# A change to a kernel

A Trainium2 kernel in raw Bass. Each change is traced through the code before it is run; then its result is given, and at the end why.

## The inputs

From the reference program:

~~~python
D_MODEL = 1024
BATCH = 1
SEQ = 512
DEPTH = 2
CTX_LEN = 256
GRID_W = 64
EPS = 1e-6
FOURIER_GROUPS = 4
FOURIER_GD = 64
FOURIER_W = FOURIER_GROUPS * FOURIER_GD
ATT_HEADS = 8
ATT_KV_HEADS = 2
ATT_GROUP = ATT_HEADS // ATT_KV_HEADS
HEAD_DIM = 64
ATT_W = ATT_HEADS * HEAD_DIM
ATT_KV_W = ATT_KV_HEADS * HEAD_DIM
HG_HEADS = 4
HG_DK = 64
HG_DV = 64
HG_W = HG_HEADS * HG_DK
MIX_W = FOURIER_W + ATT_W + HG_W
OFF_FOURIER = 0
OFF_Q = OFF_FOURIER + FOURIER_W
OFF_K = OFF_Q + ATT_W
OFF_V = OFF_K + ATT_KV_W
OFF_FF = OFF_V + ATT_KV_W
OFF_FB = OFF_FF + HG_W
OFF_I = OFF_FB + HG_W
OFF_HQ = OFF_I + HG_W
OFF_G = OFF_HQ + HG_W
PROJ_W = OFF_G + HG_W
D_FF = -(-8 * D_MODEL // (3 * 256)) * 256
ROPE_THETA = 10000.0
Q_BLOCK = 128
HG_CHUNK = 64
N_EVEN = (DEPTH + 1) // 2
N_ODD = DEPTH // 2
D_FF_2 = 2816
NORM_EPS = 1e-6
ATTN_HEADS = 8
ATTN_WIDTH = ATTN_HEADS * HEAD_DIM
ROT_DIM = HEAD_DIM // 4
ROPE_THETA_2 = 500000.0
MOBA_BLOCK = 256
MOBA_TOPK = 3
MOBA_Q_CHUNK = 32
def setup_inputs(seed=0):
    out = dict(first_inputs(seed))
    for name, value in second_inputs(seed + 1).items():
        if name != "x":
            out[name + "_2"] = value
    return out
def setup_inputs(seed=0):
    import zlib
    import numpy as np
    out = dict(_drawn_inputs(seed))
    spreads = {}
    factors = {'q_norm': 8.0,
     'k_norm': 8.0,
     'hg_norm': 4.688,
     'lru_gate_a_b_2': 39.458,
     'lru_gate_x_b_2': 8.0}
    for name, (base, spread) in spreads.items():
        noise = np.random.default_rng([zlib.crc32(name.encode()), seed]).standard_normal(out[name].shape)
        drawn = base * np.exp(spread * noise) if base else spread * noise
        out[name] = __import__('jax').numpy.asarray(drawn.astype(out[name].dtype))
    for name, factor in factors.items():
        out[name] = (out[name] * factor).astype(out[name].dtype)
    return out
~~~

## The kernel

This version passes the check below. Parts that the changes do not touch are left out, as marked.

~~~python
import numpy as np
import concourse.bass as bass
from concourse import mybir
F32 = mybir.dt.float32
F32R = mybir.dt.float32r
U8 = mybir.dt.uint8
ALU = mybir.AluOpType
ACT = mybir.ActivationFunctionType
AX_X = mybir.AxisListType.X
P = 128
D = 1024
NC = D // P
SEQ, CTX = 512, 256
TOK = SEQ + CTX
BANK = 512
DEPTH = 2
HD = 64
# ... lines 18 to 31 left out
    at, n = {}, 0
# ... lines 33 to 37 left out
        at[name] = n
# ... lines 39 to 42 left out
    at, n = {}, 0
# ... lines 44 to 53 left out
def ffn_stages(name):
    return [s for g, nk in enumerate(GROUPS[name]) for s in ((f"{name}.up{g}", nk), (f"{name}.down{g}", 4))]
FIRST, N_PANELS = panel_starts()
FOUR = FIRST["ff1.down2"]
SEVENS = {FIRST[up] + i: (up, i) for up in SEVEN for i in range(GROUPS[up[:-4]][int(up[-1])])}
def slot_of(n):
    if n < FOUR or FIRST["in0"] + 4 <= n < FIRST["out0"]:
        return n % 2
    return (n - FIRST["in0"]) % 4 if n < FIRST["out0"] else (n - FIRST["out0"]) % 4
def earlier_of(n):
    return max((q for q in range(n) if slot_of(q) == slot_of(n)), default=None)
def freed_by(n):
    n = earlier_of(n)
    if n not in SEVENS:
        return "panel", n
    up, i = SEVENS[n]
# ... lines 70 to 76 left out
def split_steps():
    at, n, wide = {}, 1, wide_starts()
    for i in range(N_PANELS):
        at[i] = []
# ... lines 81 to 95 left out
    first = FIRST["out0"]
    at["mo"] += [n for n in at[first] if n == first + 2]
    at[first] = [n for n in at[first] if n != first + 2]
    for first in late_starts():
        own = range(first, first + 4)
        at["late", first] = [n for i in own for n in at[i] if n not in own]
        for i in own:
            at[i] = [n for n in at[i] if n in own]
    return at
AT_PANELS = 14
HG_STEPS = [[2], [2, 0, 2, 1, 2, 1]]
LATE = ["ff1.down2"] + [name for l in range(DEPTH) for name in (f"a{l}.down2", f"out{l}", f"b{l}.down2")]
PARTS = [slice(0, SEQ // 2), slice(SEQ // 2, SEQ), slice(0, SEQ)]
WHOLE = 2
BEGUN = 6
SPLITS = split_steps()
ENTERED = entered_stages() | {0} | {FIRST[name] + p for name in ("ff0.up0", "wi1", "ff1.up0") for p in range(2)}
FACTORS = {"P1": (4, "B11"), "P2": (5, "B21"), "P6": (6, "t2"), "P5": (1, "t1"), "P3": (3, "B22"), "P7": (0, "t3"),
           "Q4": (2, "t4")}
def place(m):
# ... lines 116 to 121 stand in the diff
    return WHOLE if m < 4 else h
class Signal:
    def __init__(self, sem, by=1):
        self.sem, self.by, self.n, self.at, self.final = sem, by, 0, {}, False
    def up(self, instruction, *keys):
        instruction.then_inc(self.sem, self.by)
        self.n += self.by
        for key in keys:
            self.at[key] = self.n
    def mark(self, *keys):
        for key in keys:
            self.at[key] = self.n
    def __getitem__(self, key):
# ... lines 135 to 145 left out
def program(nc, xT, cvec, cols, panels, ada_panels, w_four, lru_gates, mats, rope1, rope2, dft_x, dft_c, masks,
# ... lines 147 to 149 left out
    block_summed = Signal(semaphore("block_summed"))
    matmul_done = Signal(semaphore("matmul_done"))
    panel_high = Signal(semaphore("panel_high"))
    panel_low = Signal(semaphore("panel_low"))
    scalar_wrote = Signal(semaphore("scalar_wrote"))
    vector_wrote = Signal(semaphore("vector_wrote"))
# ... lines 156 to 167 left out
    B, T, H, L, A, V, G = (block_summed, matmul_done, panel_high, panel_low, scalar_wrote, vector_wrote,
                           gpsimd_wrote)
    signals = [B, T, H, L, A, V, G, const_landed, cvec_landed, table_landed, heads_landed, out_landed]
# ... lines 171 to 184 left out
    WH = [keep.take(f"WH{s}", [P, NC, 2 * P], F32R) for s in range(2)]
    WL = [keep.take(f"WL{s}", [P, NC, 2 * P], F32R) for s in range(2)]
# ... lines 187 to 196 left out
    for s in (2, 3):
        top = Shelf(base + 219 * 1024 - 256 - (4 - s) * 2 * 4 * PANEL)
        WH.append(top.take(f"WH{s}", [P, NC, 2 * P], F32R))
        WL.append(top.take(f"WL{s}", [P, NC, 2 * P], F32R))
    eps = keep.take("eps", [P, 1])
    one = keep.take("one", [P, 1])
# ... lines 203 to 208 left out
    PS = nc.psum_tensor("PS", [P, 8, BANK], F32).__enter__()
    ONES, EYE, BO, RQ, D0, D1, R0, R1, R2, DC, DS = (M[:, j, :] for j in range(11))
    first = -(-keep.at // 256) * 256
    shelf = Shelf(first)
    ring_start = [shelf.take(f"ada_start{s}", [P, NC, 2 * P]) for s in range(6)]
    mix1 = []
    for l in range(DEPTH):
        shelf = Shelf(first if l == 0 else base + 219 * 1024 - 256 - UN * TOK * 4)
        b = {"U": shelf.take(f"U_{l}", [P, UN, TOK])}
        top = shelf.at if l == 0 else first
# ... lines 219 to 271 left out
    def seven_buffers(name, at, n, order, lower_left):
        shelf, half, b = Shelf(at), n // 2, {}
# ... lines 274 to 280 left out
        low, high, lo, hi = slice(0, NC // 2), slice(NC // 2, NC), slice(0, half), slice(half, n)
# ... lines 282 to 297 left out
    YS = [shelf.take(f"YS{s}", [P, SEQ]) for s in range(2)]
# ... lines 299 to 301 left out
    for l in range(DEPTH):
# ... lines 303 to 309 left out
        more = (4, 8)[l]
        low, high = Shelf(second), Shelf(second + 4 * tile)
# ... lines 312 to 337 left out
    def emit(te, ac, ve, gp, sp):
# ... lines 339 to 341 left out
        def wait_bank(b):
            if b in emptied:
                signal, key = emptied[b]
                te.wait_ge(*signal[key])
# ... lines 346 to 356 left out
        def sp_panels():
            for n in range(N_PANELS):
# ... lines 359 to 363 left out
                if n >= 2:
                    sp.wait_ge(*L[n - 2])
# ... lines 366 to 377 left out
        def hgrn_steps(l):
            n = 0
            for u, count in enumerate(HG_STEPS[l]):
                yield u - 1, list(range(n, n + count))
# ... lines 382 to 386 left out
        def sp_hgrn_panels(l):
# ... lines 388 to 392 left out
            for q in range(2 * sum(HG_STEPS[l])):
                s, h = q % len(pieces), q % 2
                if q >= len(pieces):
                    sp.wait_ge(*T[(name, "half", q - len(pieces))])
# ... lines 397 to 399 left out
        def ac_split(n):
            s = slot_of(n)
# ... lines 402 to 404 left out
            H.up(ac.activation(WH[s].rearrange("p k n -> p (k n)"), raw[:, n % 2, :], ACT.Copy), n)
        def ve_split(n):
            s = slot_of(n)
            ve.wait_ge(*H[n])
            L.up(ve.tensor_tensor(WL[s].rearrange("p k n -> p (k n)"), raw[:, n % 2, :],
                                  WH[s].bitcast(F32).rearrange("p k n -> p (k n)"), ALU.subtract), n)
        def te_gemm(name, n, nk, XH, XL, ctx, ready, evac, beside=None, start=0):
            p0 = FIRST[name]
            for p in range(start, n):
                s = slot_of(p0 + p)
                te.wait_ge(*L[p0 + p])
                for j in range(2):
                    if beside:
                        beside(p, j)
                    m = 2 * p + j
                    wait_bank(j)
                    if ctx:
                        wait_bank(2 + j)
                    for k in range(nk):
                        if m == 0:
                            ready(k)
                        for q, (w, x) in enumerate(((WH, XH), (WH, XL), (WL, XH))):
                            st, end = k == 0 and q == 0, k == nk - 1 and q == 2
                            lhsT = w[s][:, k, j * P:(j + 1) * P]
                            t = te.matmul(PS[:, j, :], lhsT, x[:, k, 0:SEQ], start=st, stop=end)
                            if ctx:
                                t = te.matmul(PS[:, 2 + j, 0:CTX], lhsT, x[:, k, SEQ:TOK], start=st, stop=end)
                    B.up(t, (name, m))
                    if j == 1:
                        B.mark(("panel", p0 + p))
# ... lines 435 to 440 stand in the diff
                beside(k)
                ready(k)
                for j in range(2):
                    if k == 0:
                        te.wait_ge(*L[p0])
                        wait_bank(j)
                        wait_bank(2 + j)
                    for q, (w, x) in enumerate(((WH, XH), (WH, XL), (WL, XH))):
                        st, end = k == 0 and q == 0, k == NC - 1 and q == 2
                        lhsT = w[0][:, k, j * P:(j + 1) * P]
                        te.matmul(PS[:, j, :], lhsT, x[:, k, 0:SEQ], start=st, stop=end)
                        t = te.matmul(PS[:, 2 + j, 0:CTX], lhsT, x[:, k, SEQ:TOK], start=st, stop=end)
                    if k == NC - 1:
                        B.up(t, (name, j))
                        evac(j, j)
            B.mark(("panel", p0))
        def te_product(to, s, j, k, XH, XL, cols, last, first=0):
            for q, (w, x) in enumerate(((WH, XH), (WH, XL), (WL, XH))):
                t = te.matmul(PS[:, to, cols], w[s][:, k, j * P:(j + 1) * P], x(k)[:, cols],
                              start=k == first and q == 0, stop=k == last and q == 2)
            return t
        def te_wide(name, stage, n, XH, XL, evac, before, place, beside=None):
            p0 = FIRST[name]
            def opened(m):
                te.wait_ge(*L[p0 + m // 2])
                wait_bank(place(m))
            def closed(t, m):
                B.up(t, (name, m))
                if m % 2:
                    B.mark(("panel", p0 + m // 2))
                evac(m, place(m))
            for k in range(NC):
# ... lines 473 to 477 left out
                for m in range(4):
                    if k == 0:
                        opened(m)
                    te_product(place(m), slot_of(p0 + m // 2), m % 2, k, XH, XL, PARTS[0], NC - 1)
            for m in (4, 5):
                opened(m)
                for k in range(NC):
                    te_product(place(m), slot_of(p0 + m // 2), m % 2, k, XH, XL, PARTS[0], NC - 1)
            for k in range(NC):
# ... lines 487 to 489 left out
                for m in range(6):
                    t = te_product(place(m), slot_of(p0 + m // 2), m % 2, k, XH, XL, PARTS[1], NC - 1)
# ... lines 492 to 494 left out
            for m in range(6, 2 * n):
# ... lines 496 to 498 left out
                for k in range(NC):
                    t = te_product(place(m), slot_of(p0 + m // 2), m % 2, k, XH, XL, PARTS[WHOLE], NC - 1)
# ... lines 501 to 503 left out
        def te_late(name, nk, XH, XL, ready, evac, before, begun=0, lead=2):
            p0 = FIRST[name]
            def products(m, h, ks):
                first = first_k(m)
                if ks[0] == first:
                    te.wait_ge(*L[p0 + m // 2])
                    wait_bank(late_bank(m, h))
                for k in ks:
                    if m == 0:
                        ready(k)
                    t = te_product(late_bank(m, h), slot_of(p0 + m // 2), m % 2, k, XH, XL, PARTS[h], nk - 1, first)
                if ks[-1] == nk - 1:
                    B.up(t, (name, m, h))
                    if m % 2 and h:
                        B.mark(("panel", p0 + m // 2))
                    evac(m, h, late_bank(m, h))
# ... lines 520 to 559 left out
        def ac_gemm(name, n, evac, beside=None, taken=()):
# ... lines 561 to 570 left out
        def ve_gemm(name, n, evac, beside=None, taken=()):
# ... lines 572 to 627 left out
        def ve_normed(name, XH, XL, ctx, gain, shift, ahead=None, after=None, kept=False):
# ... lines 629 to 658 left out
        def ac_normed(name, XH, ctx, shift, free=None, store=None):
# ... lines 660 to 680 left out
        def ve_raw(name, XH, XL, c, ctx, gain):
            ve.wait_ge(*A[(name, "raw high", c)])
# ... lines 683 to 686 left out
        def te_raw(name, run, XH, XL, ctx, norm_ctx, evac):
            p0 = FIRST[run]
# ... lines 689 to 705 left out
            def panel(p, at, ready, done):
                s = slot_of(p0 + p)
                for k in range(NC):
                    ready(k)
                    for j in range(2):
                        if k == 0:
                            te.wait_ge(*L[p0 + p])
# ... lines 713 to 735 left out
            te.wait_ge(*L[p0])
            bias_parts()
            panel(0, 0, lambda k: te.wait_ge(*V[(name, "raw", k)]), raw_done)
            panel(1, 4, te_normed(name, True), lambda k, t: None)
        def ac_enter1(name, run, XH, norm_ctx, shift, store=None):
# ... lines 741 to 748 left out
        def ve_enter1(name, run, XH, XL, norm_ctx, gain, shift, kept=False):
# ... lines 750 to 768 left out
        def gp_ada(name, into, signal, panel, back=None):
# ... lines 770 to 772 left out
        def te_ada_parts(name, panel, ring, landed, m):
            te.wait_ge(*landed[(name, panel)])
# ... lines 775 to 780 left out
        def te_ada_sum(name, panel, AD, m, by):
            te.wait_ge(*by[(name, "parts", panel)])
# ... lines 783 to 788 left out
        def ac_ada_parts(name, panel, AD, m):
            ac.wait_ge(*T[(name, "parts", panel)])
# ... lines 791 to 794 left out
        def ve_ada_parts(name, panel, AD, m):
            ve.wait_ge(*T[(name, "parts", panel)])
# ... lines 797 to 800 left out
        def ve_ada_bias(name, panel, m, n=2):
            ve.wait_ge(*T[(name, "ada", panel)])
# ... lines 803 to 957 left out
        def te_project(l):
            b = mix1[l]
            for at, to, ctx in project_spans(l):
                name = run_of(l, at)
                def evac(m, to, name=name, ctx=ctx, raw=l and at == 0):
                    bank(to, *((V, name, "raw", m) if raw and m < 2 else (A, name, "x", m)))
                    if ctx:
                        bank(2 + to, V, name, "c", m)
                ready = te_normed(f"wi{l}", True) if at == 0 else (lambda k: None)
# ... lines 967 to 972 left out
        def ac_project(l):
# ... lines 974 to 978 left out
            for at, to, ctx in project_spans(l):
                name = run_of(l, at)
                def evac(m, j, name=name, at=at):
                    first = l and at == 0
                    if first and m < 2:
                        return
                    ac.wait_ge(*B[(name, m)])
                    A.up(ac.activation(b["U"][:, 2 * at + m, 0:SEQ], PS[:, 4 + j if first and m < 4 else j, :], ACT.Copy),
                         (name, "x", m))
                ac_gemm(name, to - at, evac, ac_ada("wi0", b) if l == 0 else None)
        def ve_project(l):
# ... lines 990 to 995 left out
            for at, to, ctx in project_spans(l):
                name = run_of(l, at)
                def evac(m, j, name=name, at=at, ctx=ctx):
                    u = b["U"][:, 2 * at + m, :]
                    if l and at == 0 and m < 2:
                        ve.wait_ge(*B[(name, m)])
                        V.up(ve.tensor_tensor(u[:, 0:SEQ], PS[:, j, :], RS[:, 0:SEQ], ALU.mult), (name, "raw", m))
                        ve.wait_ge(*V.now())
                        V.up(ve.tensor_scalar(u[:, 0:SEQ], u[:, 0:SEQ], shb[:, 2 * m:2 * m + 1], None, ALU.add))
                    if ctx:
                        ve.wait_ge(*B[(name, m)])
                        V.up(ve.tensor_copy(b["U"][:, 2 * at + m, SEQ:TOK], PS[:, 2 + j, 0:CTX]), (name, "c", m))
# ... lines 1008 to 1038 left out
        def te_rotate(name, rotate, src, N, step="rot"):
# ... lines 1040 to 1060 left out
        def ac_turned(name, dst, n):
            for j in range(n):
                ac.wait_ge(*T[(name, "turn", j)])
                A.up(ac.activation(dst(j), PS[:, 4 + j % 2, 0:P], ACT.Copy), (name, "turn", j))
        def rows(h):
            return slice(h * HD, (h + 1) * HD)
        def te_attend(name, b, tiles, Q, K, Vt, kv_ready, prep, panels=None, banks=range(4), between=None):
# ... lines 1068 to 1086 left out
            def turn(g, h):
                q0, k0, nk, dm = tiles[g % n]
                nkt, low = nk // P, nk // P // 2
# ... lines 1090 to 1153 left out
        def ac_attend(name, b, tiles, scale, other=None, panels=None):
# ... lines 1155 to 1168 left out
            def turn(g, h):
                q0, k0, nk, dm = tiles[g % n]
                half = nk // P // 2 * P
# ... lines 1172 to 1198 left out
        def ve_attend(name, b, tiles, dest, mask, scale, prep, other=None, panels=None):
# ... lines 1200 to 1219 left out
            def turn(g, h):
                q0, k0, nk, dm = tiles[g % n]
                half = nk // P // 2 * P
# ... lines 1223 to 1483 left out
        def halves(ap, h):
            return ap.rearrange("p f (b t) -> p f b t", t=2 * h)
# ... lines 1486 to 1536 left out
        def te_hgrn(l):
# ... lines 1538 to 1595 left out
            def increments(d):
# ... lines 1597 to 1599 left out
                for i, j in enumerate(visits(d)[:-1]):
                    for f in range(2):
                        at = (i % 4) * P + f * HD
                        for hh in range(2):
                            r = slice(hh * HD, (hh + 1) * HD)
                            cut = slice(f * P + hh * HD, f * P + (hh + 1) * HD)
# ... lines 1606 to 1611 left out
            def into(j, f, hh):
                to = 4 + 2 * f + j // 4
                first = (to, hh) not in opened
                opened.add((to, hh))
                return PS[hh * HD:(hh + 1) * HD, to, (j % 4) * P:(j % 4 + 1) * P], first
            def outputs():
# ... lines 1618 to 1621 left out
                for j in range(N // P):
                    for f in range(2):
                        for hh in range(2):
                            to, first = into(j, f, hh)
# ... lines 1626 to 1628 left out
            def state_outputs(d):
                te.wait_ge(*V[(name, "S", d)])
                te.wait_ge(*V[(name, "raised", UNITS - 2 + d)])
                for j in range(N // P):
                    i = visits(d).index(j)
                    for f in range(2):
                        for hh in range(2):
                            if i:
                                r = slice(hh * HD, (hh + 1) * HD)
                                to, first = into(j, f, hh)
# ... lines 1639 to 1700 left out
        def ac_hgrn(l):
# ... lines 1702 to 1715 left out
            def panel_parts(m, to):
                ac.wait_ge(*T[(name, "half", 2 * m + 1)])
# ... lines 1718 to 1765 left out
        def ve_hgrn(l):
# ... lines 1767 to 1776 left out
            for d in range(2):
                F = b["F"][d]
# ... lines 1779 to 1801 left out
            def raised(u):
# ... lines 1803 to 1810 left out
                ms = summed_at(l, u)
                if ms:
                    ve.wait_ge(*T[(name, "sum", ms[-1])])
                for i, m in enumerate(ms):
                    panel, at = hgrn_panel(l, m), 4 * i + (0 if l else BANK // 2)
# ... lines 1816 to 1892 left out
        def ve_square_sum(name, key, u, n, first=False):
# ... lines 1894 to 1907 left out
        def te_out1(l):
            b, name, ctx = mix1[l], f"wo{l}", l == 0
            N = TOK if ctx else SEQ
            def products(m, k):
                s, to, cut = slot_of(FIRST[name] + m // 2), out_bank(l, m), slice(m % 2 * P, (m % 2 + 1) * P)
                if k == 0:
                    te.wait_ge(*L[FIRST[name] + m // 2])
# ... lines 1915 to 1954 left out
        def ac_out1(l):
# ... lines 1956 to 1959 left out
            def evac(m, j):
                ac.wait_ge(*V[(name, "x", m)])
                if m >= 2:
                    ac.wait_ge(*V[(name, "square", m - 2, "added")])
                A.up(ac.activation(SQ[j][:, 0:n], X[:, m, 0:n], ACT.Square), (name, "square", m))
                ac_raw(f"ff{l}", ffn[f"ff{l}"]["XH"], m, l == 0, gain_of(l, SC_F))
# ... lines 1966 to 1970 left out
        def ve_out1(l):
# ... lines 1972 to 1975 left out
            def evac(m, j):
                ve_add_to_x(name, l, G_A, m, out_bank(l, m), l == 0)
                ve_square_sum(f"ff{l}", (name, "square", m), j, n)
                ve_raw(f"ff{l}", ffn[f"ff{l}"]["XH"], ffn[f"ff{l}"]["XL"], m, l == 0, gain_of(l, SC_F))
# ... lines 1980 to 1987 left out
        def ac_kept(name, b, half, shift):
            def store(c):
                k = c % (NC // 2)
                low, high = (b["F"][f"{c // (NC // 2) + 1}{j}"] for j in (1, 2))
# ... lines 1992 to 1998 left out
        def ve_token_sum(name, b, t):
            F, E = b["F"], b["TE"]
# ... lines 2001 to 2015 left out
        def te_seven(up, n, b, half):
            p0, name = FIRST[up], up[:-4]
            banks = {"P1": lambda i: 4 + i % 2, "P2": lambda i: i % 2, "P7": lambda i: 6 + i % 2}
            banks |= {"P6": banks["P1"], "P5": banks["P1"], "P3": banks["P1"], "Q4": banks["P7"]}
            def product(f, i):
                q, t = FACTORS[f]
                first = f in ("P1", "P2", "P7")
# ... lines 2023 to 2028 left out
            def rows_two(i):
                te.wait_ge(*V[(up, "A22 low", i)])
                te.wait_ge(*V[(up, "C22", i)])
                te.wait_ge(*V[(name, "t4", "L")])
                product("Q4", i)
                bank(6 + i % 2, V, up, "C21", i)
            def first_row(i):
                te.wait_ge(*L[p0 + i])
# ... lines 2037 to 2039 left out
            for t in ("t1", "t2", "t3"):
                te.wait_ge(*V[(name, t, "L")])
            for i in range(n):
                te.wait_ge(*V[(up, "A1 low", i)])
# ... lines 2044 to 2050 left out
                te.wait_ge(*V[(up, "a2 low", i)])
# ... lines 2052 to 2055 left out
                for f in ("P5", "P7") if i else ("P7", "P5"):
                    if f == "P5":
                        te.wait_ge(*V[(up, "a1 low", i)])
                        te.wait_ge(*A[(up, "s1", i)])
                    else:
                        te.wait_ge(*V[(up, "a3 low", i)])
# ... lines 2062 to 2074 left out
        def ac_seven(up, n, b, half, N):
            p0 = FIRST[up]
            for i in range(n):
                G_ = b["G"][i % 2]
                if i == 0:
                    ac.wait_ge(*B[freed_by(p0 + 1)])
# ... lines 2081 to 2122 left out
        def ac_seven_hidden(up, i, b):
            ac.wait_ge(*V[(up, "hidden", i)])
            A.up(ac.activation(b["HH"][:, i, :], b["G"][i % 2], ACT.Copy), (up, "HH", i))
        def ve_seven_sums(up, i):
# ... lines 2127 to 2130 left out
            else:
                ve.wait_ge(*V[(up, "a1 low", i - 1)])
# ... lines 2133 to 2135 left out
        def ve_seven_ahead(up, i):
            n = FIRST[up] + i
            ve.wait_ge(*A[(up, "A1 high", i)])
# ... lines 2139 to 2148 left out
        def ve_seven_a2(up, i):
            ve.wait_ge(*A[(up, "a2 high", i)])
            V.up(ve.tensor_tensor(SL[:, op(up, 6), :], SE[:, op(up, 6), :], SH[:, op(up, 6), :].bitcast(F32), ALU.subtract), (up, "a2 low", i))
        def ve_seven(up, n, b, half, N):
            p0, U = FIRST[up], b["U"]
            def low(f, q, src, i):
                ve.wait_ge(*A[(up, f"{f} high", i)])
                return ve.tensor_tensor(SL[:, op(up, q), :], src, SH[:, op(up, q), :].bitcast(F32), ALU.subtract)
            def lower_right(i):
                ve.wait_ge(*B[(up, "P7", i)])
                ve.wait_ge(*A[(up, "s2", i)])
                if i:
                    ve.wait_ge(*V[(up, "hidden", i - 1)])
# ... lines 2162 to 2166 left out
            def hidden(i):
                ve.wait_ge(*A[(up, "silu high", i)])
                ve.wait_ge(*V[(up, "C21", i)])
                V.up(ve.tensor_tensor(b["G"][i % 2], b["G"][i % 2], U[:, 0:N], ALU.mult), (up, "hidden", i))
            def hidden_low(i):
                ve.wait_ge(*A[(up, "HH", i)])
                V.up(ve.tensor_tensor(b["HL"][:, i, :], b["G"][i % 2], b["HH"][:, i, :].bitcast(F32), ALU.subtract),
                     (up, "HL", i))
            for i in range(n):
# ... lines 2176 to 2179 left out
                if i >= 2:
                    ve.wait_ge(*V[(up, "HL", i - 2)])
# ... lines 2182 to 2208 left out
        def te_ffn1(l):
            name, ctx, n = f"ff{l}", l == 0, TOK if l == 0 else SEQ
            b = ffn[name]
            for g, nk in enumerate(GROUPS[name]):
                up, down = f"{name}.up{g}", f"{name}.down{g}"
                def evac_up(m, to):
# ... lines 2215 to 2219 left out
                def evac_down(m, j):
                    for q in range(conds(ctx)):
                        bank(2 * q + j, V, down, "x", m)
# ... lines 2223 to 2228 left out
                ready = lambda k: te.wait_ge(*V[(up, "HL", k)])
# ... lines 2230 to 2234 left out
        def ac_ffn1(l):
# ... lines 2236 to 2240 left out
            for g, nk in enumerate(GROUPS[name]):
                up, down = f"{name}.up{g}", f"{name}.down{g}"
                def evac_up(m, j):
                    c = m // 2
                    if j == 0:
                        raw = g == 0 and m == 0
                        ac.wait_ge(*(V[(up, "gated")] if raw else B[(up, m)]))
                        if c:
                            ac.wait_ge(*V[(up, "HL", c - 1)])
                        elif g:
                            ac.wait_ge(*V[(f"{name}.up{g - 1}", "HL", GROUPS[name][g - 1] - 1)])
# ... lines 2252 to 2255 left out
                    else:
                        ac.wait_ge(*V[(up, "hidden", c)])
                        A.up(ac.activation(b["HH"][:, c, :], b["GA"][:], ACT.Copy), (up, "HH", c))
                def evac_down(m, j):
                    if g == len(GROUPS[name]) - 1:
                        ac.wait_ge(*V[(down, "x", m)])
                        if m >= 2:
                            ac.wait_ge(*V[(down, "square", m - 2, "added")])
                        A.up(ac.activation(SQ[j][:, 0:n], X[:, m, 0:n], ACT.Square), (down, "square", m))
                        ac_raw("wi1", mix1[1]["XH"], m, True, gain_of(1, SC_A))
# ... lines 2266 to 2281 left out
        def ve_ffn1(l):
# ... lines 2283 to 2286 left out
            for g, nk in enumerate(GROUPS[name]):
                up, down = f"{name}.up{g}", f"{name}.down{g}"
# ... lines 2289 to 2292 left out
                def evac_up(m, j):
# ... lines 2294 to 2298 left out
                    if j == 1:
                        ve.wait_ge(*B[(up, m)])
                        ve.wait_ge(*A[(up, "silu", c)])
# ... lines 2302 to 2311 left out
                        ve.wait_ge(*A[(up, "HH", c)])
                        V.up(ve.tensor_tensor(b["HL"][:, c, :], b["GA"][:], b["HH"][:, c, :].bitcast(F32),
                                              ALU.subtract), (up, "HL", c))
# ... lines 2315 to 2326 left out
                def evac_down(m, j):
                    ve_add_to_x(down, l, G_F, m, j, ctx)
                    if g == len(GROUPS[name]) - 1:
                        ve_square_sum("wi1", (down, "square", m), j, n)
                        ve_raw("wi1", mix1[1]["XH"], mix1[1]["XL"], m, True, gain_of(1, SC_A))
# ... lines 2332 to 2346 left out
        def ve_last_result(m, h):
            cols, down = PARTS[h], "ff1.down2"
            ve.wait_ge(*B[(down, m, h)])
            V.up(ve.scalar_tensor_tensor(X[:, m, cols], PS[:, late_bank(m, h), cols], mod[:, 1, m + G_F, 0:1],
                                         X[:, m, cols], ALU.mult, ALU.add), (down, "x", m, h))
        RN = YS[0]
# ... lines 2353 to 2378 left out
        def ac_boundary(before, producer, result, stage, high, store=None):
# ... lines 2380 to 2427 left out
        def ve_boundary(before, producer, result, stage, low, start, x):
# ... lines 2429 to 2433 left out
            def chunk(c, h):
                start(c, h)
                x(c, h)
                if c:
                    low(c - 1, h)
# ... lines 2439 to 2469 left out
            V.mark(("rooted", before, 0))
            low(7, 0)
# ... lines 2472 to 2476 left out
            V.mark(("rooted", before, 1))
            low(7, 1)
# ... lines 2479 to 2484 left out
        def ac_high(stage, XH, g):
            def high(c, h):
                cols = PARTS[h]
                A.up(ac.activation(XH[:, c, cols], X[:, c, cols], ACT.Identity, scale=col("pre", g * NC + c)),
                     (stage, "XH", c, h))
            return high
        def ve_low(stage, XH, XL, g):
            def low(c, h):
                cols = PARTS[h]
                ve.wait_ge(*A[(stage, "XH", c, h)])
                V.up(ve.scalar_tensor_tensor(XL[:, c, cols], X[:, c, cols], col("pre", g * NC + c),
                                             XH[:, c, cols].bitcast(F32), ALU.mult, ALU.subtract), (stage, "XL", c, h))
            return low
# ... lines 2498 to 2503 left out
        def ve_post(name, before, g, src):
# ... lines 2505 to 2511 left out
            def x(c, h):
                cols = PARTS[h]
                ve.wait_ge(*V[(name, "start", c, h)])
                V.up(ve.tensor_tensor(X[:, c, cols], X[:, c, cols], YS[c % 2][:, cols], ALU.add), (name, "x", c, h))
            return start, x
        def ac_down_result(name):
            def result(m, h):
                ac.wait_ge(*V[(f"{name}.down2", "x", m, h)])
                ac_half_square(f"{name}.y", m, h, ffn[name]["Y"][:, m, :])
            return result
        def ve_down_result(name):
            def result(m, h):
                Y, cols, down = ffn[name]["Y"], PARTS[h], f"{name}.down2"
                ve.wait_ge(*B[(down, m, h)])
                V.up(ve.tensor_tensor(Y[:, m, cols], PS[:, late_bank(m, h), cols], Y[:, m, cols], ALU.add),
                     (down, "x", m, h))
            return result
        def ve_halve(g):
            V.up(ve.tensor_scalar(col("post", g * NC, NC), col("post", g * NC, NC), 0.5, None, ALU.mult))
        def te_ffn2(name, before):
            b = ffn[name]
            for g, nk in enumerate(GROUPS[name]):
                up, down = f"{name}.up{g}", f"{name}.down{g}"
                def evac_up(m, to):
                    bank(to, V, up, "gated" if m % 2 == 0 else "up" if g == 0 and m < 4 else "hidden", m // 2)
                def evac_down(m, to):
                    bank(to, V, down, "x", m)
                def evac_late(m, h, to):
                    bank(to, V, down, "x", m, h)
# ... lines 2541 to 2550 stand in the diff
            b, gate = ffn[name], gates_of(name)
            for g, nk in enumerate(GROUPS[name]):
                up, down = f"{name}.up{g}", f"{name}.down{g}"
                def silu(c):
                    ac.wait_ge(*V[(up, "gated", c)])
                    A.up(ac.activation(gate(c), gate(c), ACT.Silu), (up, "silu", c))
                def high(c):
# ... lines 2558 to 2564 stand in the diff
                            for c in range(2):
                                step(c)
                ac_gemm(up, nk, evac_up)
                if g < len(GROUPS[name]) - 1:
                    ac_gemm(down, 4, lambda m, j: None)
        def ve_ffn2(name, g3):
            b, Y, gate = ffn[name], ffn[name]["Y"], gates_of(name)
# ... lines 2572 to 2584 stand in the diff
                    V.up(ve.tensor_tensor(b["HL"][:, c, :], gate(c), b["HH"][:, c, :].bitcast(F32), ALU.subtract),
                         (up, "HL", c))
                def first_two():
                    for c in range(2):
                        gated(c)
                    for c in range(2):
                        ve.wait_ge(*B[(up, 2 * c + 1)])
                        V.up(ve.tensor_tensor(SQ[c][:, 0:SEQ], PS[:, place(2 * c + 1), :], RN[:], ALU.mult), (up, "up", c))
                    for c in range(2):
                        ve.wait_ge(*V[(up, "up", c)])
                        ve.wait_ge(*A[(up, "silu", c)])
# ... lines 2596 to 2624 stand in the diff
        def gates_of(name):
            return lambda c: RS[:, 0:SEQ] if c % 2 else ffn[name]["GA"][:]
        def ffn_result(name):
            return lambda c: ffn[name]["Y"][:, c, :]
        def chunk_of(l, m):
            return m if l else (m + 12) % 20
        def gp_in2():
            b = mix2[0]
            gp.wait_ge(*B[("panel", FIRST["a0.down2"] + 3)])
            table_landed.up(gp.dma_start(b["WG"][:], lru_gates))
            table_landed.up(gp.dma_start(b["tab"][:], rope2))
            table_landed.up(gp.dma_start(b["cm"][:], causal), "mo")
        def te_in2(l):
            b, name = mix2[l], f"in{l}"
            def evac(m, to):
                bank(to, V, name, "u", m)
            te_wide(name, name, (10, 12)[l], whole(b["XH"]), whole(b["XL"]), evac, f"a{l}.y", place if l else place_two,
# ... lines 2642 to 2655 left out
        def ve_in2(l):
            b, name = mix2[l], f"in{l}"
            def evac(m, j):
                ve.wait_ge(*B[(name, m)])
                V.up(ve.tensor_tensor(b["U"][chunk_of(l, m)], PS[:, (place if l else place_two)(m), :], RN[:],
                                      ALU.mult), (name, "u", m))
                if l and m >= 2 * NC:
                    ve_short_conv(b, name, m - 2 * NC, b["y"][j])
            ve_gemm(name, (10, 12)[l], evac,
# ... lines 2665 to 2667 left out
        def ac_tap(c):
            b = mix2[1]
            ac.wait_ge(*V[("in1", "gated", c)])
# ... lines 2671 to 2685 left out
        def ve_short_conv(b, name, c, y):
# ... lines 2687 to 2689 left out
            V.up(ve.tensor_tensor(cx, cx, U[c + NC], ALU.mult), (name, "gated", c))
            ve.wait_ge(*A[(name, "tap", c)])
            for back in range(1, 3):
                if back > 1:
                    ve.wait_ge(*V.now())
                V.up(ve.scalar_tensor_tensor(y[:, back:SEQ], cx[:, 0:SEQ - back], col("c_conv", c + (2 - back) * NC),
                                             y[:, back:SEQ], ALU.mult, ALU.add))
            ve.wait_ge(*V.now())
            V.up(ve.tensor_tensor(U[c], U[c], y[:], ALU.mult), (name, "conv", c))
        def te_beside_in(m):
            b = mix2[0]
            if 9 <= m < 13:
# ... lines 2702 to 2705 left out
                for g in range(2):
                    to = 2 + 2 * (c % 3) + g
                    wait_bank(to)
                    T.up(te.matmul(PS[:, to, :], b["WG"][:, g, c, :], b["lru_x"][:, c, :], start=True, stop=True),
                         ("lru", c, "gate", g))
                    bank(to, A, "lru", c, "gate", g)
# ... lines 2712 to 2724 left out
        def ac_beside_in(m):
# ... lines 2726 to 2732 left out
            if 9 <= m < 13:
                c = m - 9
                for g, (dst, bias) in enumerate((("lru_r", "ba"), ("lru_i", "bx"))):
                    ac.wait_ge(*T[("lru", c, "gate", g)])
# ... lines 2737 to 2754 left out
        def ve_beside_in(m):
# ... lines 2756 to 2781 left out
            if 10 <= m < 14:
                c = m - 10
                r, i_ = b["lru_r"][:, c, :], b["lru_i"][:, c, :]
                ve.wait_ge(*A[("lru", c, "gate", 0)])
                ve.wait_ge(*V[("lru", "sp")])
                V.up(ve.tensor_scalar(r, r, b["sp"][:, c:c + 1], None, ALU.mult))
                ve.wait_ge(*A[("lru", c, "gate", 1)])
# ... lines 2789 to 2829 left out
        def te_begin_out(g, s):
# ... lines 2831 to 2833 left out
            b, p0, k = mix2[0], FIRST["out0"], i // 2
# ... lines 2835 to 2837 left out
            if k == 0:
                te.wait_ge(*L[p0 + pair])
# ... lines 2840 to 2893 left out
        def te_out2(l):
            b, name = mix2[l], f"out{l}"
            def evac(m, h, to):
                bank(to, *((V, name, "x", m, h) if l == 0 and m < BEGUN else (A, name, "square", m, h)))
            te_late(name, NC, lambda k: b["XHr"][k], lambda k: b["XLr"][k],
                    lambda k: te.wait_ge(*(G if l and k < NC - 1 else V)[(name, "XL", k)]), evac, name,
# ... lines 2900 to 2983 left out
        def scalar_program():
# ... lines 2985 to 3002 left out
            for l in range(DEPTH):
                a, i, o, f = f"a{l}", f"in{l}", f"out{l}", f"b{l}"
                high = ac_high(a, ffn[a]["XH"], 3 * l)
# ... lines 3006 to 3019 left out
        def vector_program():
# ... lines 3021 to 3038 left out
            for l in range(DEPTH):
                a, i, o, f = f"a{l}", f"in{l}", f"out{l}", f"b{l}"
                low = ve_low(a, ffn[a]["XH"], ffn[a]["XL"], 3 * l)
# ... lines 3042 to 3084 left out
        for first, w in pairs:
# ... lines 3086 to 3131 left out
        same = s // (2 * h) == t // h
# ... lines 3133 to 3152 left out
def quartered(panel):
    w = panel.reshape(-1, P, NC, 2, P)
    low, high = w[:, :, :NC // 2], w[:, :, NC // 2:]
    return np.stack([low[:, :, :, 0], high[:, :, :, 0], high[:, :, :, 1], low[:, :, :, 1]], 2).reshape(-1, P, PANEL)
def ffn_panels(name, gate, up, down):
    both = np.concatenate([gate.reshape(D, DFF // P, P), up.reshape(D, DFF // P, P)], 2).reshape(D, 2 * DFF)
    both = column_panels(both)
    out, at = [], 0
    for g, nk in enumerate(GROUPS[name]):
# ... lines 3162 to 3171 left out
    two = lambda v: np.concatenate([v, v], -1)
# ... lines 3173 to 3213 left out
~~~

## The check

Each version is built for the chip and then run in the instruction-level simulator with its race detector on. The run must end, and the outputs must be finite and agree with the reference within bounds. A version can fail by a data race, a semaphore race, a deadlock, NaN or inf, wrong values, a read of memory that it has not written, or a refusal by the build. The simulator fills memory that was never written with NaN and refuses most reads of bytes that still belong to an earlier tile. The race detector takes semaphore waits and drains, with what follows from them, as order. Queue order serves between TensorE's matmuls and transposes, except in the row-tile case below; on another engine it does not order a compute instruction's write after an earlier compute instruction's read, whatever the distance. It also counts as data races, when nothing orders them, two engines on one PSUM bank and 32-partition quadrant, reads included; two matmuls from different row tiles of one tiling mode into one bank and quadrant; and two Pool instructions in which different Q7 cores both read or both write the same 16 partitions, the cores being counted from each operand's start partition. A wait on an engine's compute instruction covers its earlier compute instructions. Most reads of SBUF or PSUM bytes last written under another tensor's name are refused, padding included.

## Change 1, to the kernel above

~~~diff
--- before.py
+++ after.py
@@ -116,6 +116,15 @@
     return {4: 4, 5: 7, 6: 5}.get(m, m if m < 4 else (1, 0, 3, 2)[(m - 7) % 4])
 def place_two(m):
     return place(m) if m < 7 else m % 2
+def rows_banks(turn):
+    return ((0, 2, 1, 3), (0, 1, 3, 2), (0, 3, 2, 1))[turn % 3]
+def rows_bank(turn, order, m):
+    return rows_banks(turn + m // 4)[order.index(m % 4)]
+def turns(g):
+    up, down = ((None, 0), (2, 6), (8, None))[g]
+    return up, down
+GATES_FIRST = (0, 2, 1, 3)
+IN_TURN = (0, 1, 2, 3)
 def late_bank(m, h):
     return m if h == WHOLE else ((4, 7, 0, 1), (2, 3, 4, 7))[h][m - 4]
 def early_part(m, h):
@@ -435,6 +444,38 @@
                     evac(m, j)
                 if beside:
                     beside(p, 2)
+        def te_rows(name, n, nk, XH, XL, ready, evac, order, turn):
+            p0 = FIRST[name]
+            def halves(m, to, k, rows, first, last):
+                s, cut = slot_of(p0 + m // 2), slice(m % 2 * P, m % 2 * P + P)
+                for q, (w, x) in enumerate(((WH, XH), (WH, XL), (WL, XH))):
+                    yield (PS[:, to, :], w[s][rows, k, cut], x[rows, k, 0:SEQ],
+                           first and k == 0 and q == 0, last and k == nk - 1 and q == 2)
+            for g in range(n // 2):
+                ms, to = [4 * g + i for i in order], rows_banks(turn + g)
+                for m in ms:
+                    te.wait_ge(*L[p0 + m // 2])
+                for i in range(4):
+                    upper, lower = ms[i], ms[i - 1]
+                    if i < 3:
+                        wait_bank(to[i])
+                    if i == 0:
+                        wait_bank(to[3])
+                    for k in range(nk):
+                        if g == 0 and i == 0:
+                            ready(k)
+                        for a, b in zip(halves(upper, to[i], k, rows(0), i < 3, i == 3),
+                                        halves(lower, to[i - 1], k, rows(1), i == 0, i > 0)):
+                            t = te.matmul(*a[:3], start=a[3], stop=a[4])
+                            u = te.matmul(*b[:3], start=b[3], stop=b[4])
+                    if i == 3:
+                        B.up(t, (name, upper))
+                        evac(upper, to[3])
+                    if i:
+                        B.up(u, (name, lower))
+                        evac(lower, to[i - 1])
+                for p in (2 * g, 2 * g + 1):
+                    B.mark(("panel", p0 + p))
         def te_first(name, XH, XL, ready, beside, evac):
             p0 = FIRST[name]
             for k in range(NC):
@@ -2541,10 +2582,10 @@
                 if g == 0:
                     te_wide(up, name, nk, whole(b["XH"]), whole(b["XL"]), evac_up, before, place)
                 else:
-                    te_gemm(up, nk, NC, b["XH"], b["XL"], False, lambda k: None, evac_up)
+                    te_rows(up, nk, NC, b["XH"], b["XL"], lambda k: None, evac_up, GATES_FIRST, turns(g)[0])
                 ready = lambda k: te.wait_ge(*V[(up, "HL", k)])
                 if g < len(GROUPS[name]) - 1:
-                    te_gemm(down, 4, nk, b["HH"], b["HL"], False, ready, evac_down)
+                    te_rows(down, 4, nk, b["HH"], b["HL"], ready, evac_down, IN_TURN, turns(g)[1])
                 else:
                     te_late(down, nk, whole(b["HH"]), whole(b["HL"]), ready, evac_late, f"{name}.y")
         def ac_ffn2(name):
@@ -2558,7 +2599,14 @@
                     ac.wait_ge(*V[(up, "hidden", c)])
                     A.up(ac.activation(b["HH"][:, c, :], gate(c), ACT.Copy), (up, "HH", c))
                 def evac_up(m, j):
-                    if g or m >= 4:
+                    if g:
+                        if j:
+                            for c in (m // 2 - 1, m // 2) if m % 4 == 3 else ():
+                                high(c)
+                        elif m % 4 == 0:
+                            silu(m // 2)
+                            silu(m // 2 + 1)
+                    elif m >= 4:
                         (high if j else silu)(m // 2)
                     elif m == 0:
                         for step in (silu, high):
@@ -2572,13 +2620,15 @@
             ve_halve(g3)
             for g, nk in enumerate(GROUPS[name]):
                 up, down = f"{name}.up{g}", f"{name}.down{g}"
+                def gate_bank(c):
+                    return rows_bank(turns(g)[0], GATES_FIRST, 2 * c) if g else place(2 * c)
                 def gated(c):
                     ve.wait_ge(*B[(up, 2 * c)])
                     if c >= 2:
                         ve.wait_ge(*V[(up, "HL", c - 2)])
                     elif g:
                         ve.wait_ge(*V[(f"{name}.up{g - 1}", "HL", GROUPS[name][g - 1] - 1)])
-                    V.up(ve.tensor_tensor(gate(c), PS[:, place(2 * c) if g == 0 else 0, :], RN[:], ALU.mult),
+                    V.up(ve.tensor_tensor(gate(c), PS[:, gate_bank(c), :], RN[:], ALU.mult),
                          (up, "gated", c))
                 def low(c):
                     ve.wait_ge(*A[(up, "HH", c)])
@@ -2596,29 +2646,48 @@
                         V.up(ve.tensor_tensor(gate(c), gate(c), SQ[c][:, 0:SEQ], ALU.mult), (up, "hidden", c))
                     for c in range(2):
                         low(c)
+                def two_gates(c):
+                    for i in (c, c + 1):
+                        gated(i)
+                        ve.wait_ge(*A[(up, "silu", i)])
+                        V.up(ve.tensor_tensor(gate(i), gate(i), RN[:], ALU.mult), (up, "gate", i))
+                def two_hidden(c):
+                    for i in (c, c + 1):
+                        ve.wait_ge(*B[(up, 2 * i + 1)])
+                        ve.wait_ge(*V[(up, "gate", i)])
+                        V.up(ve.tensor_tensor(gate(i), PS[:, rows_bank(turns(g)[0], GATES_FIRST, 2 * i + 1), :], gate(i),
+                                              ALU.mult), (up, "hidden", i))
+                    for i in (c, c + 1):
+                        low(i)
                 def evac_up(m, j):
                     c = m // 2
-                    if g == 0 and m < 4:
+                    if g:
+                        if m % 4 == 0:
+                            two_gates(c)
+                        elif m % 4 == 2:
+                            two_hidden(c - 1)
+                    elif m < 4:
                         if m == 0:
                             first_two()
                             gated(2)
                     elif j == 0:
-                        if g or m > 4:
+                        if m > 4:
                             gated(c)
                         ve.wait_ge(*A[(up, "silu", c)])
                         V.up(ve.tensor_tensor(gate(c), gate(c), RN[:], ALU.mult), (up, "gate", c))
                     else:
                         ve.wait_ge(*B[(up, m)])
                         ve.wait_ge(*V[(up, "gate", c)])
-                        V.up(ve.tensor_tensor(gate(c), PS[:, place(m) if g == 0 else 1, :], gate(c), ALU.mult),
+                        V.up(ve.tensor_tensor(gate(c), PS[:, place(m), :], gate(c), ALU.mult),
                              (up, "hidden", c))
                         low(c)
                 def evac_down(m, j):
+                    done = PS[:, rows_bank(turns(g)[1], IN_TURN, m), :]
                     ve.wait_ge(*B[(down, m)])
                     if g == 0:
-                        V.up(ve.tensor_copy(Y[:, m, :], PS[:, j, :]), (down, "x", m))
+                        V.up(ve.tensor_copy(Y[:, m, :], done), (down, "x", m))
                     else:
-                        V.up(ve.tensor_tensor(Y[:, m, :], PS[:, j, :], Y[:, m, :], ALU.add), (down, "x", m))
+                        V.up(ve.tensor_tensor(Y[:, m, :], done, Y[:, m, :], ALU.add), (down, "x", m))
                 ve_gemm(up, nk, evac_up)
                 if g < len(GROUPS[name]) - 1:
                     ve_gemm(down, 4, evac_down)
~~~

### Trace

1. Hunks in order.
   - New `rows_banks`, `rows_bank`, `turns`, `GATES_FIRST` and `IN_TURN` give a rotation over PSUM banks 0 to 3.
   - New `te_rows`: each contraction over 128 partitions is cut in two halves of 64 (`rows(0)`, `rows(1)`). It writes `PS[:, to, :]`, waits on `L` and `wait_bank`, and raises `B`.
   - `te_ffn2`: ups with g > 0 and downs with g < 2 move from `te_gemm` to `te_rows`.
   - `ac_ffn2`: for g > 0, silu and high run in pairs.
   - `ve_ffn2`: `gate_bank`, `two_gates` and `two_hidden` are added, and `evac_down` reads the rotated bank.

2. Do producer and reader agree on the bank? `te_rows` uses `to = rows_banks(turn + g)` with `ms = [4 * g + i for i in order]`. The reader uses `rows_banks(turn + m // 4)[order.index(m % 4)]`. For up1, turn 2, group 0: the banks are (0,3,2,1) and ms = 0,2,1,3, so m=0 is in bank 0, m=2 in 3, m=1 in 2 and m=3 in 1. The reader gives m=2 index 1, bank 3, and m=3 index 3, bank 1. For a down, `IN_TURN` makes the index m % 4. They agree. The turns 0, 2, 6, 8 suit two groups per down and four for up1. `GROUPS` itself is left out, so an odd panel count cannot be excluded from the printed lines.

3. Does each bank get both halves with the right flags? By hand:
   - i=0: upper ms[0] into to[0] with start; lower `ms[-1]` = ms[3] into `to[-1]` = to[3] with start (`i == 0`).
   - i=1: upper ms[1] into to[1] with start; lower ms[0] into to[0], no start, stop at the end.
   - i=2: upper ms[2] into to[2] with start; lower ms[1] into to[1].
   - i=3: upper ms[3] into to[3], no start, stop; lower ms[2] into to[2], stop.

   Each bank gets one start and one stop. The arithmetic sum is complete, so values alone are not the fault.

4. Are banks waited on before the first write? At i=0 there are `wait_bank(to[0])` and `wait_bank(to[3])`; at i=1 and 2, `wait_bank(to[i])`. All four are covered. In the next group of up1, turn 3, the banks are (0,2,1,3): it waits first on bank 0, emptied by the first gate, and on bank 3, emptied by the second gate. Both are released by `two_gates`, which needs only `B` of ms[0], ms[1] and scalar's silu.

5. Do the waits close a cycle? The tensor queue waits `L` for both panels of a group first. Panels alternate over two slots for n < FOUR, so a pair can be resident together; `B.mark(("panel", ...))` frees both after the group. Finishing a group does not need that group's `two_hidden`: its four banks depend only on earlier tenants. Scalar at m % 4 == 0 runs silu for c and c+1, while vector at m % 4 == 0 runs gated c, waits silu c, then gated c+1. Scalar's second silu waits for that gated. High at m % 4 == 3 follows both hidden writes. No cycle appears; the split interleaving in `ac_gemm` and `ve_gemm` is left out.

6. Are SBUF hazards around the gates closed? The `gate(c)` buffers alternate between `GA` and `RS`. `gated` waits HL of c-2 (or the previous group's last HL for c = 0, 1), so the earlier tenant has been read. `(up, "gate", i)` is written after silu and waited on by `two_hidden`; `low` waits HH, which waits hidden. These close.

7. Are the operands legal? K=64 slices start at partitions 0 and 64, both row positions that the Trainium skill allows; the output covers 128 partitions of one 2 KiB bank with 512 fp32. `rows` inside the inner `halves` is a parameter, and the calls `rows(0)`, `rows(1)` in `te_rows` reach the outer function. No SBUF is added.

8. Are the two row tiles ordered where they share a bank? Within a step the pair goes to different banks: at i=1 the upper goes to to[1], the lower to to[0]. But to[0] was written throughout i=0 by `rows(0)`, and is written from the start of i=1 by `rows(1)`. The issue sequence at the boundary is: upper into to[0] (k = nk-1, q = 2), lower into to[3], then `wait_bank(to[1])`, upper into to[1], lower into to[0]. So the last upper write and the first lower write of to[0] come from different row tiles of one tiling mode, into one bank and all four quadrants, three matmuls apart.

9. Could some wait order that pair? `wait_bank(to[1])` waits for the evacuation of an older tenant of another bank, signalled for matmuls before this group; it does not cover the i=0 uppers. `ready(k)` runs only at g == 0, i == 0. The `L` waits stand before i=0. No increment is attached to the i=0 matmuls at all: the first `B.up` of a group is at i=1. No drain is issued. Hence only queue order is left.

10. Does queue order serve? The Trainium skill's PSUM page says that different row tiles may not access one bank at the same time and that software must synchronise them; such a pair measured as a collision or as silently wrong sums. The check excepts row tiles from TensorE queue order. The TensorE page's measurement that matmuls start and end in program order speaks for the rotation working in practice, but it is not an order the check grants. The intermediate upper into to[1] orders only its own row tile; its link to the lower into to[0] is again across tiles.

11. Does it recur? At i=2 it recurs on to[1], at i=3 on to[2], and also on to[3], whose lowers ran at i=0 and uppers run at i=3. For to[3] the waits at i=1 and i=2 again concern older tenants. The first instance falls in down0 of `a0`, turn 0, bank 0, at the i=0 to i=1 boundary.

12. Weighing. Banks, flags, gate buffers and queue progress hold on the printed lines. The one open access is the handover of an accumulating bank from one row half to the other with no semaphore between, present in every group on every schedule. The forecast is a data race reported on PSUM; the remaining doubt is whether program-order completion is accepted for matmuls separated by others.

Verdict before the run: it fails with a data race (chance of passing: 27 in 100).

### Result

The version failed with a data race.

~~~text
PsumBankConflict: PSUM bank conflict (core 0): PE WRITE(PS) and the earlier PE WRITE(PS) both use PSUM bank 0, partitions 0-31, and nothing orders them: the earlier instruction is PE instruction #10425 and engine PE is only synchronized with PE instructions through #10378. PSUM collision: two Tensor Engine matmuls from different row tiles (stationary operands at SBUF partitions 0 and 64, tiling mode 64x128) write the same PSUM bank quadrant (partitions 0-127 and 0-127) without ordering. The PE array runs different row tiles of one tiling mode concurrently; on trn2 this is NRT error 1004 (PSUM_COLLISION) at 4 or more fp32 columns per matmul and silently wrong sums at 1-2 columns.
Prior Instruction I-13840 :  PE Matmult out=[dt.float32@PS_set:[[4096, 128], [1, 512]]] in=[dt.float32r@HH_a0_274_set+3584:[[4096, 64], [1, 512]], dt.float32r@WL2_66_set+1792:[[2048, 64], [1, 128]]] start_tensor_calc=False stop_tensor_calc=False tile_size=(64, 128) tile_position=(0, 0) 
Current Instruction I-13844 :  PE Matmult out=[dt.float32@PS_set:[[4096, 128], [1, 512]]] in=[dt.float32r@HH_a0_274_set+262144:[[4096, 64], [1, 512]], dt.float32r@WH2_65_set+131072:[[2048, 64], [1, 128]]] start_tensor_calc=False stop_tensor_calc=False tile_size=(64, 128) tile_position=(64, 0) 
~~~

## Trying a fix

Step 8 found it: I-13840, upper rows at (0, 0), and I-13844, lower rows at (64, 0), hand over bank 0 in `te_rows`, while PE #10425 exceeds #10378. Each step needs a completion wait on the preceding step; this also closes bank `to[3]`.

~~~diff
--- before.py
+++ after.py
@@ -458,4 +458,6 @@
                 for i in range(4):
                     upper, lower = ms[i], ms[i - 1]
+                    if i:
+                        te.wait_ge(*B[("rows", name, g, i - 1)])
                     if i < 3:
                         wait_bank(to[i])
@@ -472,6 +474,7 @@
                         B.up(t, (name, upper))
                         evac(upper, to[3])
+                    B.up(u, ("rows", name, g, i))
                     if i:
-                        B.up(u, (name, lower))
+                        B.mark((name, lower))
                         evac(lower, to[i - 1])
                 for p in (2 * g, 2 * g + 1):
~~~

The last lower matmul of each step now raises `B`, and the next step waits for it, covering the earlier upper matmuls as well. Every handover inside a group is ordered, and `wait_bank` orders the next tenant. `B` gains one count per group; each wait follows its own increment in the tensor queue. The remaining risk is a hidden deadlock in the left-out split schedule, or a later race. Chance of passing: 77 in 100.

The patched version passed the check.

The run confirms that the completion wait at each step closes the bank handovers, and that no later fault in the left-out split schedule stops this check; the patched version was not run on a chip. The patch cures the fault. It gives up the overlap of neighbouring steps of a group, since the upper matmuls wait too. The rotation and the row halves stay, and no other printed place needs mending.

## Why change 1 failed

Matmuls from different row tiles of one tiling mode into one PSUM bank and quadrant need synchronisation by software, by the check and the Trainium skill's PSUM page. The old `te_gemm` used all 128 rows, one row tile, so queue order served there.

That page reports error 1004 or wrong sums for such overlaps on trn2, so the hazard is real. Whether this pair would overlap is not run.

The trace in hindsight. The forecast was right. Step 8 decided it; step 9 showed that no wait closes the pair, and step 11 named the right bank and boundary.

Step 4 is false: "needs only `B` of ms[0], ms[1] and scalar's silu". `gated` also waits for an `HL`: c-2, or the previous group's last.

Step 5's "Panels alternate over two slots for n < FOUR" does not describe these panels: the message shows slot 2 (`WL2`, `WH2`), which `n % 2` cannot give.

Steps 2 and 5 rested partly on the left-out `GROUPS`, `ac_gemm` and `ve_gemm`; the patched version passed with them unchanged. The first run settles step 12's doubt: the check does not accept program order across row tiles of one tiling mode that write one PSUM bank and quadrant, even with other matmuls between.

To carry over. When matmuls from different row tiles of one tiling mode write one PSUM bank and quadrant, whether or not they accumulate there, look for a drain, a wait or a chain of waits that covers the last matmul of one row tile before the first of the other. Matmuls in between do not supply it. A wait for another bank supplies it only if it covers that last matmul or a later one; here each `wait_bank` covered only matmuls issued before the group.
